# A change to a kernel

A Trainium2 kernel in Tile for eight cores. Each change is traced through the code before it is run; then its result is given, and at the end why.

## The inputs

From the reference program:

~~~python
D_MODEL = 1024
BATCH = 1
SEQ = 256
DEPTH = 1
D_PLE = 256
D_ATTN = D_MODEL // 2
HEAD_DIM = 64
N_ATTN_HEADS = D_ATTN // HEAD_DIM
D_POOL = D_MODEL - D_ATTN
POOL_WINDOWS = (2, 4, 8, 16)
N_POOL_GROUPS = len(POOL_WINDOWS)
POOL_GROUP_DIM = D_POOL // N_POOL_GROUPS
D_MIX = D_ATTN + D_POOL
D_IN_PROJ = 3 * D_ATTN + D_POOL
MOBA_BLOCK = 256
MOBA_TOPK = 3
Q_CHUNK = 64
REL_BUCKETS = 32
REL_MAX_DIST = 128
N_EXPERT_GROUPS = 4
EXPERTS_PER_GROUP = 8
D_EXPERT = 512
TOP_K_INNER = 2
RMS_EPS = 1e-6
kernel_name = "hymba_moba_pool_hiermoe_block"
_drawn_inputs = setup_float32
def setup_float32(seed: int = 0) -> dict:
    key = jax.random.key(0)
    ks = jax.random.split(key, 24)
    f32 = jnp.float32
    nrm = lambda k, shape, s: jax.random.normal(k, shape, f32) * s
    L, G, E = DEPTH, N_EXPERT_GROUPS, EXPERTS_PER_GROUP
    return {
        "x": nrm(ks[0], (BATCH, SEQ, D_MODEL), 1.0),
        "p": nrm(ks[1], (DEPTH, BATCH, SEQ, D_PLE), 1.0),
        "g_mix": 1.0 + nrm(ks[2], (L, D_MODEL), 0.05),
        "w_in": nrm(ks[3], (L, D_MODEL, D_IN_PROJ), D_MODEL ** -0.5),
        "w_pool": nrm(ks[4], (L, N_POOL_GROUPS, POOL_GROUP_DIM, POOL_GROUP_DIM), POOL_GROUP_DIM ** -0.5),
        "pool_scale": 1.0 + nrm(ks[5], (L, D_POOL), 0.1),
        "w_out": nrm(ks[6], (L, D_MIX, D_MODEL), D_MIX ** -0.5),
        "rel_bias": nrm(ks[7], (REL_BUCKETS, N_ATTN_HEADS), 0.5),
        "g_ffn": 1.0 + nrm(ks[8], (L, D_MODEL), 0.05),
        "w_r1": nrm(ks[9], (L, D_MODEL, G), D_MODEL ** -0.5),
        "b_r1": nrm(ks[10], (L, G), 0.01),
        "w_r2": nrm(ks[11], (L, G, D_MODEL, E), D_MODEL ** -0.5),
        "b_r2": nrm(ks[12], (L, G, E), 0.01),
        "w_gate": nrm(ks[13], (L, G, E, D_MODEL, D_EXPERT), D_MODEL ** -0.5),
        "w_up": nrm(ks[14], (L, G, E, D_MODEL, D_EXPERT), D_MODEL ** -0.5),
        "w_down": nrm(ks[15], (L, G, E, D_EXPERT, D_MODEL), D_EXPERT ** -0.5),
        "g_ple": 1.0 + nrm(ks[16], (L, D_MODEL), 0.05),
        "w_ple_proj": nrm(ks[17], (L, D_PLE, D_MODEL), D_PLE ** -0.5),
        "w_ple_gate": nrm(ks[18], (L, D_MODEL, D_MODEL), D_MODEL ** -0.5),
        "g_final": 1.0 + nrm(ks[19], (D_MODEL,), 0.05),
    }
def setup_float32(seed=0):
    import zlib
    import numpy as np
    out = dict(_drawn_inputs(seed))
    spreads = {}
    factors = {'b_r1': 8.0, 'b_r2': 3.13, 'g_ple': 7.163}
    for name, (base, spread) in spreads.items():
        noise = np.random.default_rng([zlib.crc32(name.encode()), seed]).standard_normal(out[name].shape)
        drawn = base * np.exp(spread * noise) if base else spread * noise
        out[name] = __import__('jax').numpy.asarray(drawn.astype(out[name].dtype))
    for name, factor in factors.items():
        out[name] = (out[name] * factor).astype(out[name].dtype)
    return out
def setup_inputs():
    return {k: jnp.asarray(v).astype(jnp.bfloat16) for k, v in setup_float32(0).items()}
~~~

## The kernel

This version passes the check below. Lines that stand in the diff are not repeated here, as marked.

~~~python
from contextlib import ExitStack
import numpy as np
import ml_dtypes
import concourse.bass as bass
import concourse.tile as tile
from concourse import mybir
BF = mybir.dt.bfloat16
F32 = mybir.dt.float32
ALU = mybir.AluOpType
ACT = mybir.ActivationFunctionType
AX = mybir.AxisListType
GROUPS = [list(range(8))]
ALL = ("core_a", "core_b", "hbm")
EPS = 1e-6
NEG = -1e30
CAP = 64
# ... lines 17 to 23 stand in the diff
        "w_gate": (None, None, ALL, None, None),
        "w_up": (None, None, ALL, None, None),
        "w_down": (None, None, ALL, None, None),
    }
def _rel_bucket(n):
    n = np.maximum(n, 0)
    nf = np.maximum(n, 1).astype(np.float32)
    large = 16 + (np.log(nf / np.float32(16)) / np.float32(np.log(8.0)) * 16).astype(np.int32)
# ... lines 32 to 44 stand in the diff
        for to in range(256):
            lo = max(to + 1 - w, 0)
            for ti in range(lo, to + 1):
                band[g, ti // 2, ti % 2, pos(to)] += 1.0 / (to + 1 - lo)
            band[g, to // 2, to % 2, pos(to)] -= 1.0
    p = np.arange(128)
    cb = np.zeros((128, 256), np.float32)
    for b in range(2):
        for a in range(16):
            cb[a::16, 32 * b + 2 * a + b] = 1.0
    cb[:, 64:128] = np.arange(64) - 256
    cb[:, 128:256] = (p[:, None] % 32 == p[None, :] % 32) / 1024.0
    return oh.astype(bf), band.reshape(512, 512).astype(bf), cb.astype(bf)
def kernel(tc, ins, outs):
    nc = tc.nc
    oh_np, band_np, cb_np = _tables()
    oh_d = nc.inline_tensor(oh_np, name="c_onehot")
    band_d = nc.inline_tensor(band_np, name="c_band")
    cb_d = nc.inline_tensor(cb_np, name="c_bf")
    x_d, out_d = ins["x"], outs[0]
    ET = mybir.EngineType
    ET_ALL = [ET.PE, ET.Activation, ET.DVE, ET.SP, ET.Pool]
    with (
        tc.sbuf_pool(name="sb", bufs=1) as sb,
        tc.psum_pool(name="ps", bufs=7) as pp,
        tc.psum_pool(name="ps2", bufs=1) as pp2,
        tc.manual_schedule(engines={ET.PE, ET.Activation, ET.DVE, ET.SP}),
        ExitStack() as es,
    ):
        def T(shape, dt=BF, name=None, tag=None):
            return sb.tile(shape, dt, name=name, tag=tag or name)
        def PS(name, dt=F32):
            n = 512 if dt == F32 else 1024
            return pp.tile([128, n], dt, name=name, tag="ps")
        R1 = T([128, 2, 1024], name="R1")
        H2 = T([128, 2, 1024], name="H2")
# ... lines 81 to 88 stand in the diff
        ident = T([128, 128], name="ident")
# ... lines 90 to 95 stand in the diff
            if len(stream) >= DEPTH:
                tc.add_manual_dep(i.ins, stream[-DEPTH].ins.name, mybir.DependencyInfo(mybir.DependencyClass.Sync, mybir.DependencyReason.DATA))
            stream.append(i)
        grow = T([8, 2, 128], name="grow")
        gp.dma_start(out=grow[:, 0, :], in_=ins["g_mix"][0].rearrange("(k p) -> k p", p=128))
        oh = T([33, 512], name="oh")
        gp.dma_start(out=oh[:], in_=oh_d[:, :])
        xs = T([128, 2, 1024], name="xs")
        xr = x_d[0].rearrange("(p b) d -> p b d", b=2)
        for i in range(4):
            ld(xs[:, :, bass.ts(i, 256)], xr[:, :, bass.ts(i, 256)])
        pid_a = act.partition_id()
        wi = T([128, 8, 4, 64], name="wi")
# ... lines 109 to 129 stand in the diff
            ld(wo[0:64, 0, :], wod[bass.ds(pid_s * 64, 64), :])
# ... lines 131 to 146 stand in the diff
                           ins["w_down"][0, e, 0].rearrange("(f p) d -> p f d", p=128)[:, 2 * h:2 * h + 2, bass.ts(q, 256)])
            for k in range(8):
                for h in range(2):
                    ld(wpg[:, k, bass.ts(h, 512)], ins["w_ple_gate"][0, bass.ts(k, 128), bass.ts(h, 512)])
        relb = T([33, 1], name="relb")
        dve.memset(relb[:], NEG)
        gp.dma_start(out=relb[0:32, :], in_=ins["rel_bias"][:, :])
        gp.dma_start(out=grow[:, 1, :], in_=ins["g_ple"][0].rearrange("(k p) -> k p", p=128))
        cb = T([128, 256], name="cb")
        gp.dma_start(out=cb[:], in_=cb_d[:, :])
        flip = T([128, 128], name="flip")
        gp.affine_select(flip[:], ones[:], pattern=[[1, 128]], compare_op=ALU.is_equal, fill=0.0, base=-127, channel_multiplier=1)
        mhalf = T([128, 2], F32, name="mhalf")
        gp.memset(mhalf[:], -0.5)
        def rsq(out, in_):
            return gp.tensor_tensor(out, in_, mhalf[:, 0:out.shape[-1]], ALU.pow)
        E = [cb[:, 32 * b:32 * b + 32] for b in range(2)]
        iotam = cb[:, 64:128]
        qmat = T([128, 128], F32, name="qmat")
        id8 = T([128, 128], name="id8")
# ... lines 167 to 177 stand in the diff
        for dt in range(8):
# ... lines 179 to 198 stand in the diff
                o = o_ps[h, b] = PS("o_ps")
                mm(o[:], lhsT=id8[:], rhs=xs[:, b, bass.ts(h, 512)], start=True, stop=False)
# ... lines 201 to 218 stand in the diff
        dve.tensor_tensor(kT[:], qk_ps[64:128, 0:256], rsB[64:128, :], ALU.mult)
        vu = T([128, 2, 128], name="vu")
        for b in range(2):
            act.activation(vu[:, b, :], vu_ps[:, 128 * b:128 * b + 128], ACT.Copy, scale=rs1[:, b:b + 1])
        wpl = T([64, 128], name="wpl")
        psc = T([128, 1], name="psc")
        pscf = T([128, 1], F32, name="pscf")
        wr1 = T([128, 8, 4], name="wr1")
        wr2 = T([128, 4, 8, 8], name="wr2")
        gfc = T([128, 8], name="gfc")
        wrg = T([128, 8, 36], F32, name="wrg")
        rbias = T([32, 36], name="rbias")
        g4 = T([4, 2, 256], name="g4")
# ... lines 232 to 238 stand in the diff
            gp.dma_start(out=psc[:], in_=ins["pool_scale"][0].rearrange("(p o) -> p o", o=1), allow_slow_non_contiguous=True)
            gp.tensor_copy(qmat[:], cb[:, 128:256])
            gp.dma_start(out=wr1[:], in_=ins["w_r1"][0].rearrange("(p k) g -> p k g", p=128))
            gp.dma_start(out=wr2[:], in_=ins["w_r2"][0].rearrange("g (p k) e -> p g k e", p=128))
            gp.dma_start(out=gfc[:], in_=ins["g_ffn"][0].rearrange("(p k) -> p k", p=128))
            gp.tensor_copy(pscf[:], psc[:])
            gp.dma_start(out=rbias[:, 0:4], in_=ins["b_r1"][0:1, :].broadcast_to([32, 4]))
            gp.dma_start(out=rbias[:, 4:36], in_=ins["b_r2"][0].rearrange("(o g) e -> o (g e)", o=1).broadcast_to([32, 32]))
            gp.dma_start(out=g4[:, 0, :], in_=ins["g_ffn"][0].rearrange("(j c) -> j c", j=4))
            gp.dma_start(out=g4[:, 1, :], in_=ins["g_final"].rearrange("(j c) -> j c", j=4))
            gp.affine_select(sel[:], ones[0:4, :], pattern=[[1, 128]], compare_op=ALU.is_ge, fill=0.0, base=0, channel_multiplier=-32)
            gp.affine_select(sel[:], sel[:], pattern=[[-1, 128]], compare_op=ALU.is_ge, fill=0.0, base=31, channel_multiplier=32)
            gp.affine_select(ltri[:], ones[:], pattern=[[1, 128]], compare_op=ALU.is_gt, fill=0.0, base=0, channel_multiplier=-1)
# ... lines 252 to 259 stand in the diff
                mm(s_ps[bq][:, 128 * bk:128 * bk + 128], lhsT=qT[:, 128 * bq:128 * bq + 128],
                   rhs=kT[:, 128 * bk:128 * bk + 128], start=True, stop=False)
                mm(s_ps[bq][:, 128 * bk:128 * bk + 128], lhsT=flip[:], rhs=toes[bq][bk], start=False, stop=True)
        pl_ps = PS("pl_ps")
# ... lines 264 to 275 stand in the diff
            pe = T([128, 256], name=f"pe{bq}")
# ... lines 277 to 299 stand in the diff
            mm(a_ps[0:64, 0:256], lhsT=vu[:, bk, 0:64], rhs=PT[:, bk, :], start=bk == 0, stop=bk == 1)
        aT = T([64, 256], name="aT")
        dve.tensor_copy(aT[:], a_ps[0:64, 0:256])
        for h in range(2):
            for b in range(2):
                mm(o_ps[h, b][:], lhsT=aT[:, bass.ts(b, 128)], rhs=wo[0:64, 0, bass.ts(h, 512)], start=False, stop=True)
                eng = act.copy if b == 0 else dve.tensor_copy
                eng(P1[:, b, bass.ts(h, 512)], o_ps[h, b][:])
        for h in range(2):
            n = cc.remote_dma_broadcast_einops(R1[:, :, bass.ts(h, 512)], P1[:, :, bass.ts(h, 512)], remote_sem=sem_r1[h],
                                               rearrange="R (S a) b f -> S (R a) b f", sizes={"a": 16})
            cc.wait_inc(sem_r1[h], n, acquire=[R1[:, :, bass.ts(h, 512)]])
        gp_ps = PS("gp_ps", BF)
        nc.tensor.transpose(gp_ps[:, 0:8], grow[:, 1, :], ident[0:8, 0:8])
        dve.tensor_copy(gcf[:, 8:16], gp_ps[:, 0:8])
        gf_ps = PS("gf_ps")
        mm(gf_ps[:], lhsT=sel[:], rhs=g4[:].rearrange("j a c -> j (a c)"), start=True, stop=True)
        act.copy(gff[:].rearrange("p a c -> p (a c)"), gf_ps[:])
        x1_ps = [PS("x1_ps"), PS("x1_ps")]
        x1 = T([128, 256], F32, name="x1")
        ss2 = T([128, 1], F32, name="ss2")
        x1Tr_ps = PS("x1Tr_ps")
        R1s = R1[:].rearrange("p b (m k) -> p b k m", k=8)
        for h in range(2):
            for j in range(2 * h, 2 * h + 2):
                for b in range(2):
                    mm(x1_ps[h][32 * j:32 * j + 32, 0:256], lhsT=E[b], rhs=R1[:, b, bass.ts(j, 256)], start=b == 0, stop=b == 1)
            hs = slice(64 * h, 64 * h + 64)
            act.activation(junk[hs, 0:256], x1_ps[h][hs, 0:256], ACT.Square, accum_out=ss2[hs, :])
        for k in range(8):
            for b in range(2):
                mm(x1Tr_ps[:, bass.ts(k, 32)], lhsT=R1s[:, b, k, :], rhs=E[b], start=b == 0, stop=b == 1)
        x1Tr = T([128, 8, 32], F32, name="x1Tr")
        dve.tensor_copy(x1Tr[:].rearrange("p k t -> p (k t)"), x1Tr_ps[:, 0:256])
        lg_ps = PS("lg_ps")
        ssq = PS("ssq")
        mm(ssq[:, 0:1], lhsT=qmat[:], rhs=ss2[:], start=True, stop=True)
        for k in range(8):
            mm(lg_ps[0:32, 0:36], lhsT=x1Tr[:, k, :], rhs=wrg[:, k, :], start=k == 0, stop=k == 7)
        x1T_ps = PS("x1T_ps")
# ... lines 340 to 357 stand in the diff
        dve.tensor_reduce(nm1[:], lg[:, 0:4], AX.X, ALU.max, negate=True)
        e1 = T([32, 4], F32, name="e1")
        s1 = T([32, 1], F32, name="s1")
        act.activation(e1[:], lg[:, 0:4], ACT.Exp, bias=nm1[:], accum_out=s1[:])
        ng = T([32, 4], F32, name="ng")
        dve.tensor_scalar(ng[:], lg[:, 0:4], nm1[:], 0.0, ALU.add, ALU.is_lt)
        lm = T([32, 4, 8], F32, name="lm")
        dve.scalar_tensor_tensor(lm[:], ng[:].unsqueeze(2).broadcast_to([32, 4, 8]), NEG, lg[:, 4:36].rearrange("t (g e) -> t g e", g=4), ALU.mult, ALU.add)
        lmf = lm[:].rearrange("t g e -> t (g e)")
        top = T([32, 8], F32, name="top")
        dve.max(top[:], lmf)
        dm = T([32, 32], F32, name="dm")
# ... lines 370 to 375 stand in the diff
        den2 = T([32, 1], F32, name="den2")
        dve.scalar_tensor_tensor(exm[:], lmf, top[:, 1:2], ex[:], ALU.is_ge, ALU.mult, accum_out=den2[:])
        rd2 = T([32, 1], F32, name="rd2")
        dve.reciprocal(rd2[:], den2[:])
        gt = T([32, 8, 4], F32, name="gt")
# ... lines 381 to 389 stand in the diff
        dve.tensor_scalar(mk[:], G[:], 0.0, None, ALU.is_gt)
        pos_ps = PS("pos_ps")
        mkf = mk[:].rearrange("p b e -> p (b e)")
        mm(pos_ps[:, 0:4], lhsT=ltri[:], rhs=mkf[:, 0:4], start=True, stop=True)
        mm(pos_ps[:, 4:8], lhsT=ltri[:], rhs=mkf[:, 4:8], start=True, stop=False)
        mm(pos_ps[:, 4:8], lhsT=ones[:], rhs=mkf[:, 0:4], start=False, stop=True)
        posm = T([128, 8], F32, name="posm")
        dve.scalar_tensor_tensor(posm[:], mkf, -256.0, pos_ps[:, 0:8], ALU.mult, ALU.add)
        mm(pos_ps[:, 8:12], lhsT=ones[:], rhs=mkf[:, 0:4], start=True, stop=False)
        mm(pos_ps[:, 8:12], lhsT=ones[:], rhs=mkf[:, 4:8], start=False, stop=True)
        gh = T([128, 2, 4], F32, name="gh")
        gp.tensor_scalar(gh[:], G[:], 0.5, None, ALU.mult)
        OH = T([128, 8, CAP], name="OH")
        dve.tensor_tensor(OH[:], iotam.unsqueeze(1).broadcast_to([128, 8, CAP]), posm[:].unsqueeze(2).broadcast_to([128, 8, CAP]), ALU.is_equal)
        Pg = T([128, 8, CAP], name="Pg")
        gp.tensor_tensor(Pg[:], OH[:], gh[:].rearrange("p b e -> p (b e)").unsqueeze(2).broadcast_to([128, 8, CAP]), ALU.mult)
        xtra = T([128, 2, 1024], name="xtra", tag="P1")
        gp.memset(xtra[:], 0.0)
        hd = T([128, 8, 256], name="hd")
        cmax = T([128, 1], F32, name="cmax")
        cnt = T([128, 1], mybir.dt.int32, name="cnt")
        dve.tensor_reduce(cmax[:], pos_ps[:, 8:12], AX.X, ALU.max)
        dve.tensor_copy(cnt[:], cmax[:])
        def dispatch(hd, OH):
            OHb = OH[:].rearrange("p (b e) s -> p b (e s)", b=2)
            for st in range(2):
                for k in range(2):
                    d_ps = PS("d_ps")
                    for i in range(4):
                        for b in range(2):
                            mm(d_ps[:, bass.ts(i, 128)], lhsT=H2[:, b, bass.ts(4 * k + i, 128)], rhs=OHb[:, b, bass.ts(st, 128)], start=b == 0, stop=b == 1)
                    eng = act.copy if k == 0 else dve.tensor_copy
                    eng(hd[:, 4 * k:4 * k + 4, bass.ts(st, 128)], d_ps[:].rearrange("p (i s) -> p i s", i=4))
        def expert(e, hd, hid):
            gu = []
            for w in (wg, wu):
                ps_ = PS("gu_ps")
                gu.append(ps_)
                for dt in range(8):
                    for ft in range(4):
                        mm(ps_[:, 64 * ft:64 * ft + 64], lhsT=w[:, e, dt, bass.ts(ft, 128)], rhs=hd[:, dt, bass.ts(e, 64)],
                           start=dt == 0 and ft == 0, stop=dt == 7 and ft == 3)
            th = T([128, 256], F32, name=f"th{e % 2}")
            act.activation(th[:], gu[0][:, 0:256], ACT.Tanh, scale=0.5)
            tg = T([128, 256], F32, name=f"tg{e % 2}")
            dve.scalar_tensor_tensor(tg[:], th[:], 1.0, gu[0][:, 0:256], ALU.add, ALU.mult)
            dve.tensor_tensor(hid[:, e].rearrange("p f s -> p (f s)"), tg[:], gu[1][:, 0:256], ALU.mult)
        def combine_matrix(C, Pg):
            c_ps = PS("c_ps", BF)
            for st in range(2):
                for b in range(2):
                    nc.tensor.transpose(c_ps[:, 256 * st + 128 * b:256 * st + 128 * b + 128],
                                        Pg[:, 4 * b + 2 * st:4 * b + 2 * st + 2, :].rearrange("p e s -> p (e s)"), ident[:])
            act.copy(C[:].rearrange("p s t -> p (s t)"), c_ps[:, 0:512])
        def down(q, hid, ysb):
            y2_ps = PS("y2_ps")
            for st in range(2):
                for ft in range(4):
                    for ei in range(2):
# ... lines 449 to 455 stand in the diff
                for st in range(2):
                    mm(m_ps[:, bass.ts(b, 256)], lhsT=C[:, st, bass.ts(b, 128)], rhs=ysb[:, st, :], start=st == 0, stop=st == 1)
            return m_ps
        dispatch(hd, OH)
        hid = T([128, 4, 4, CAP], name="hid")
        C = T([128, 2, 256], name="C")
        pj = T([128, 256], name="pj")
        for e in range(4):
# ... lines 464 to 474 stand in the diff
            posx = T([128, npass, 4, 2], F32, name="posx", tag="pe0")
            gx = T([128, npass, 4, 2], F32, name="gx", tag="pe1")
            for r in range(npass):
                dve.tensor_scalar(posx[:, r], posm[:].rearrange("p (b e) -> p e b", b=2), float(-CAP * (r + 1)), None, ALU.add)
                dve.tensor_copy(gx[:, r], gh[:].rearrange("p b e -> p e b"))
            wdx = wu[:, 1].rearrange("p a c -> p (a c)").rearrange("p (f d) -> p f d", f=4)
            with tc.For_i(0, npass, 1) as r, tc.For_i(0, 4, 1) as e:
                act.dma_start(out=wg[:, 0], in_=ins["w_gate"][0, bass.ds(e, 1), 0].rearrange("o (k p) f -> p (o k) f", p=128))
                act.dma_start(out=wu[:, 0], in_=ins["w_up"][0, bass.ds(e, 1), 0].rearrange("o (k p) f -> p (o k) f", p=128))
                act.dma_start(out=wdx, in_=ins["w_down"][0, bass.ds(e, 1), 0].rearrange("o (f p) d -> p (o f) d", p=128))
                OHx = T([128, 2, CAP], name="OHx", tag="dg0")
                Pgx = T([128, 2, CAP], name="Pgx", tag="dg1")
                pe_, ge_ = (t[:, bass.ds(r, 1), bass.ds(e, 1), :].rearrange("p o q b -> p (o q b)").unsqueeze(2).broadcast_to([128, 2, CAP]) for t in (posx, gx))
                dve.tensor_tensor(OHx[:], iotam.unsqueeze(1).broadcast_to([128, 2, CAP]), pe_, ALU.is_equal)
                dve.tensor_tensor(Pgx[:], OHx[:], ge_, ALU.mult)
                d_ps = PS("d_ps")
                for dt in range(8):
                    for b in range(2):
                        mm(d_ps[:, bass.ts(dt, CAP)], lhsT=H2[:, b, bass.ts(dt, 128)], rhs=OHx[:, b, :], start=b == 0, stop=b == 1)
                hdx = T([128, 8, CAP], name="hdx", tag="xtra_hd")
                dve.tensor_copy(hdx[:].rearrange("p k s -> p (k s)"), d_ps[:])
                hidx = T([128, 1, 4, CAP], name="hidx", tag="xtra_hid")
                expert(0, hdx, hidx)
                c_ps = PS("c_ps", BF)
                for b in range(2):
# ... lines 500 to 506 stand in the diff
                        mm(y2_ps[0:64, :], lhsT=hidx[:, 0, ft, :], rhs=wdx[:, ft, bass.ts(h, 512)], start=ft == 0, stop=ft == 3)
                    act.copy(ysx[:, bass.ts(h, 512)], y2_ps[0:64, :])
                for h in range(2):
                    for b in range(2):
                        m_ps = PS("m_ps")
                        mm(m_ps[:], lhsT=Cx[:, bass.ts(b, 128)], rhs=ysx[:, bass.ts(h, 512)], start=True, stop=True)
                        dve.tensor_tensor(xtra[:, b, bass.ts(h, 512)], m_ps[:], xtra[:, b, bass.ts(h, 512)], ALU.add)
        x2 = T([128, 256], F32, name="x2")
        ss3 = T([128, 1], F32, name="ss3")
        x2gT = T([128, 8, 32], name="x2gT")
        def post(q):
            R3 = R3s[q]
            sl = slice(32 * q, 32 * q + 32)
            x2_ps = PS("x2_ps")
            for b in range(2):
                mm(x2_ps[sl, 0:256], lhsT=E[b], rhs=R3[:, b, :], start=b == 0, stop=b == 1)
            x2T_ps = PS("x2T_ps")
            for i in range(2):
                for b in range(2):
                    mm(x2T_ps[:, bass.ts(i, 32)], lhsT=R3[:, b, bass.ts(i, 128)], rhs=E[b], start=b == 0, stop=b == 1)
            dve.tensor_tensor(x2[sl, :], x2_ps[sl, 0:256], x1[sl, :], ALU.add)
            act.activation(junk[sl, 0:256], x2[sl, :], ACT.Square, accum_out=ss3[sl, :])
            for i in range(2):
                dt = 2 * q + i
                dve.scalar_tensor_tensor(x2gT[:, dt, :], x2T_ps[:, bass.ts(i, 32)], gcf[:, 8 + dt:9 + dt], x1g[:, dt, :], ALU.mult, ALU.add)
        gl_ps = pp2.tile([128, 512], F32, name="gl_ps", tag="gl")
# ... lines 533 to 559 stand in the diff
        post(3)
        for dt in range(3, 6):
            gl(dt)
        sp = PS("sp")
        mm(sp[:, 0:1], lhsT=qmat[:], rhs=ss3[:], start=True, stop=True)
        t3 = T([128, 1], F32, name="t3")
        dve.tensor_scalar(t3[:], sp[:, 0:1], EPS, 4.0, ALU.add, ALU.mult)
        rs3 = T([128, 1], F32, name="rs3")
        rsq(rs3[:], t3[:])
        for dt in range(6, 8):
            gl(dt)
        x2p = T([128, 256], name="x2p")
        dve.tensor_tensor(x2p[:], x2[:], pj[:], ALU.add)
        th3 = T([128, 256], name="th3")
        act.activation(th3[:], gl_ps[:, 0:256], ACT.Tanh, scale=rs3[:])
        g3 = T([128, 256], name="g3")
        dve.tensor_tensor(g3[:], th3[:], pj[:], ALU.mult)
        x3 = T([128, 256], name="x3")
        dve.tensor_tensor(x3[:], g3[:], x2p[:], ALU.add)
        x3g = T([128, 256], name="x3g")
        dve.tensor_tensor(x3g[:], x3[:], gfin, ALU.mult)
        ss4 = T([128, 1], F32, name="ss4")
        act.activation(junk[:, 0:256], x3[:], ACT.Square, accum_out=ss4[:])
        sp4 = PS("sp4")
        mm(sp4[:, 0:1], lhsT=qmat[:], rhs=ss4[:], start=True, stop=True)
        t4 = T([128, 1], F32, name="t4")
        dve.tensor_scalar(t4[:], sp4[:, 0:1], EPS, None, ALU.add)
        rs4 = T([128, 1], F32, name="rs4")
        rsq(rs4[:], t4[:])
        ob = T([128, 256], name="ob")
        dve.tensor_scalar(ob[:], x3g[:], rs4[:], None, ALU.mult)
        for j in range(4):
            n = cc.remote_dma_broadcast_einops(OA[32 * j:32 * j + 32], ob[32 * j:32 * j + 32, :], remote_sem=sem_oa[j], repeat="R p f -> S p R f")
            cc.wait_inc(sem_oa[j], n, acquire=[OA[32 * j:32 * j + 32]])
        for j in range(4):
            eng = nc.sync if j % 2 == 0 else nc.scalar
            eng.dma_start(out=out_d[0].rearrange("(r t) d -> t r d", t=32)[:, :, bass.ts(j, 256)], in_=OA[32 * j:32 * j + 32, :, :])
~~~

## The check

Each version is built for the chip and then run in the instruction-level simulator with its race detector on. The run must end, and the outputs must be finite and agree with the reference within bounds. A version can fail by a data race, a semaphore race, a deadlock, NaN or inf, wrong values, a read of memory that it has not written, or a refusal by the build. The simulator fills memory that was never written with NaN and refuses most reads of bytes that still belong to an earlier tile. Tile gives a tile its slot at its first write; tiles of one tag take their slots in the order in which the code first writes them, while other ready work may be reordered; a deadlock over slots is found when the kernel is built.

## Change 1, to the kernel above

~~~diff
--- before.py
+++ after.py
@@ -17,7 +17,7 @@
 DEPTH = 6
 def input_shard_spec():
     return {
-        "p": (None, None, ALL, None),
+        "w_ple_proj": (None, None, ALL),
         "w_pool": (None, ("core_a", "core_b"), "hbm", None),
         "pool_scale": (None, ("core_a", "core_b")),
         "rel_bias": (None, ALL),
@@ -32,13 +32,11 @@
     return np.where(n < 16, n, np.minimum(large, 31))
 def _tables():
     bf = ml_dtypes.bfloat16
-    oh = np.zeros((33, 2, 256), np.float32)
-    for k, off in enumerate((0, 1)):
-        dist = 2 * (127 - np.arange(256)) + off
-        bk = _rel_bucket(dist)
-        for i in range(256):
-            oh[bk[i] if dist[i] >= 0 else 32, k, i] = 1.0
-    oh = oh.reshape(33, 512)
+    oh = np.zeros((33, 512), np.float32)
+    dist = 255 - np.arange(512)
+    bk = _rel_bucket(dist)
+    for n in range(512):
+        oh[bk[n] if dist[n] >= 0 else 32, n] = 1.0
     band = np.zeros((4, 128, 2, 256), np.float32)
     pos = lambda tok: (tok % 2) * 128 + tok // 2
     for g, w in enumerate((2, 4, 8, 16)):
@@ -81,8 +79,9 @@
         G = T([128, 2, 4], F32, name="G")
         R3s = [T([128, 2, 256], name=f"R3{q}") for q in range(4)]
         OA = T([128, 8, 256], name="OA")
-        cc = es.enter_context(tc.collective(replica_groups=GROUPS, shared_outs=[t[:] for t in (R1, H2, G, *R3s, OA)], sems=12))
-        sem_r1, sem_h2, sem_g, sem_r3, sem_oa = cc.sems[0:2], cc.sems[2], cc.sems[3], cc.sems[4:8], cc.sems[8:12]
+        PR = T([16, 2, 8, 128], name="PR")
+        cc = es.enter_context(tc.collective(replica_groups=GROUPS, shared_outs=[t[:] for t in (R1, H2, G, *R3s, OA, PR)], sems=13))
+        sem_r1, sem_h2, sem_g, sem_r3, sem_oa, sem_pr = cc.sems[0:2], cc.sems[2], cc.sems[3], cc.sems[4:8], cc.sems[8:12], cc.sems[12]
         mm, act, dve, gp = nc.tensor.matmul, nc.scalar, nc.vector, nc.gpsimd
         ones = T([128, 128], name="ones")
         dve.memset(ones[:], 1.0)
@@ -90,6 +89,15 @@
         gp.affine_select(ident[:], ones[:], pattern=[[1, 128]], compare_op=ALU.is_equal, fill=0.0, base=0, channel_multiplier=-1)
         onesf = T([128, 128], F32, name="onesf")
         gp.memset(onesf[:], 1.0)
+        wz = T([128, 512], name="wz")
+        dve.memset(wz[:], 0.5)
+        warm = T([1, 1], name="warm")
+        act.activation(warm[:], ones[0:1, 0:1], ACT.Exp)
+        def keep_pe_clock(n):
+            f_ps = PS("f_ps")
+            for _ in range(n):
+                mm(f_ps[:], lhsT=ones[:], rhs=wz[:], start=True, stop=True)
+        keep_pe_clock(8)
         stream = []
         def ld(out, in_):
             i = nc.sync.dma_start(out=out, in_=in_)
@@ -109,21 +117,21 @@
         wiv = ins["w_in"][0].rearrange("(k p) (y h c) -> p k y h c", p=128, y=4, h=8)
         for y in range(4):
             act.dma_start(out=wi[:, :, y, :], in_=wiv[:, :, y, bass.ds(pid_a, 1), :].rearrange("p k o c -> p k (o c)"))
+        wg = T([128, 4, 8, 512], name="wg")
+        wu = T([128, 4, 8, 512], name="wu")
+        for dt in range(2):
+            ld(wg[:, 0, dt, :], ins["w_gate"][0, 0, 0, bass.ts(dt, 128), :])
         pid_s = nc.sync.partition_id()
-        warm = T([1, 1], name="warm")
-        act.activation(warm[:], ones[0:1, 0:1], ACT.Exp)
         band = T([128, 2, 256], name="band")
         ld(band[:].rearrange("p b t -> p (b t)"), band_d[bass.ds((pid_s // 2) * 128, 128), :])
         wo = T([128, 2, 1024], name="wo")
         wod = ins["w_out"][0]
         ld(wo[:, 1, 0:512], wod[bass.ds((pid_s // 2) * 128 + 512, 128), 0:512])
         frow = T([1, 512], name="frow")
-        toe0 = T([128, 128], name="toe0")
-        toe1 = T([128, 129], name="toe1")
-        wg = T([128, 4, 8, 512], name="wg")
-        wu = T([128, 4, 8, 512], name="wu")
+        toe = T([128, 258], name="toe")
         wd = T([128, 4, 4, 1024], name="wd")
-        wpp = T([128, 2, 1024], name="wpp")
+        pa = T([128, 2, 256], name="pa")
+        wpc = T([128, 2, 128], name="wpc")
         wpg = T([128, 8, 1024], name="wpg")
         def stream_weights():
             ld(wo[:, 1, 512:1024], wod[bass.ds((pid_s // 2) * 128 + 512, 128), 512:1024])
@@ -131,16 +139,16 @@
             for e in range(4):
                 for w, nm in ((wg, "w_gate"), (wu, "w_up")):
                     for dt in range(8):
-                        if w is wg and e == 0 and dt == 5:
-                            for t, o in ((toe0, 0), (toe1, 256)):
-                                fa = frow[:]
-                                nc.sync.dma_start(out=t[:], in_=bass.AP(fa.tensor, fa.offset + o, [fa.ap[0], [1, 128], [1, t.shape[1]]]))
+                        if w is wg and e == 0 and dt < 2:
+                            continue
+                        if w is wg and e == 0 and dt == 4:
+                            fa = frow[:]
+                            nc.sync.dma_start(out=toe[:], in_=bass.AP(fa.tensor, fa.offset, [fa.ap[0], [2, 128], [1, 258]]))
+                        if w is wu and e == 0 and dt == 0:
+                            ld(pa[:], ins["p"][0, 0].rearrange("(p b) d -> p b d", b=2))
+                            ld(wpc[:], ins["w_ple_proj"][0].rearrange("(p k) c -> p k c", k=2))
                         ld(w[:, e, dt, :], ins[nm][0, e, 0, bass.ts(dt, 128), :])
             for q in range(4):
-                if q == 2:
-                    for k in range(2):
-                        for h in range(2):
-                            ld(wpp[:, k, bass.ts(h, 512)], ins["w_ple_proj"][0, bass.ts(k, 128), bass.ts(h, 512)])
                 for e in range(4):
                     for h in range(2):
                         ld(wd[:, e, 2 * h:2 * h + 2, bass.ts(q, 256)],
@@ -167,11 +175,14 @@
         dve.tensor_scalar(id8[:], ident[:], 0.125, None, ALU.mult)
         ss1 = T([128, 2, 2], F32, name="ss1")
         junk = T([128, 512], name="junk")
+        junk2 = T([128, 512], name="junk2")
         hT = T([128, 8, 256], name="hT")
         gcf = T([128, 16], F32, name="gcf")
         rs1 = T([128, 2], F32, name="rs1")
         tmp1 = T([128, 2], F32, name="tmp1")
         rsd = T([128, 2, 128], F32, name="rsd")
+        for b in range(2):
+            dve.scalar_tensor_tensor(junk2[:], xs[:, b, 0:512], 1.0 / 1024, xs[:, b, 0:512], ALU.mult, ALU.mult, accum_out=ss1[:, b, 0:1])
         gt_ps = PS("gt_ps", BF)
         nc.tensor.transpose(gt_ps[:, 0:8], grow[:, 0, :], ident[0:8, 0:8])
         dve.tensor_copy(gcf[:, 0:8], gt_ps[:, 0:8])
@@ -179,20 +190,28 @@
             tp = PS("tp", BF)
             for b in range(2):
                 nc.tensor.transpose(tp[:, 128 * b:128 * b + 128], xs[:, b, bass.ts(dt, 128)], ident[:])
-            if dt % 4 == 3:
-                h = dt // 4
+            if dt == 3:
+                fps = PS("fps")
+                mm(fps[0:1, :], lhsT=relb[:], rhs=oh[:], start=True, stop=True)
+                act.copy(frow[:], fps[0:1, :])
+            if dt == 7:
                 for b in range(2):
-                    act.activation(junk[:], xs[:, b, bass.ts(h, 512)], ACT.Square, scale=1.0 / 32, accum_out=ss1[:, b, h:h + 1])
-            if dt == 7:
+                    act.activation(junk[:], xs[:, b, 512:1024], ACT.Square, scale=1.0 / 32, accum_out=ss1[:, b, 1:2])
+            if dt in (1, 3):
                 act.activation(hT[:, dt, :], tp[:, 0:256], ACT.Copy, scale=gcf[:, dt:dt + 1])
             else:
                 dve.tensor_scalar(hT[:, dt, :], tp[:, 0:256], gcf[:, dt:dt + 1], None, ALU.mult)
         dve.scalar_tensor_tensor(tmp1[:], ss1[:, :, 0], EPS, ss1[:, :, 1], ALU.add, ALU.add)
         pow1 = rsq(rs1[:], tmp1[:])
-        fps = PS("fps")
-        mm(fps[0:1, :], lhsT=relb[:], rhs=oh[:], start=True, stop=True)
-        act.copy(frow[:], fps[0:1, :])
         stream_weights()
+        qk_ps = PS("qk_ps")
+        for dt in range(8):
+            mm(qk_ps[:, 0:256], lhsT=wi[:, dt, 0:2, :].rearrange("p y c -> p (y c)"), rhs=hT[:, dt, :], start=dt == 0, stop=dt == 7)
+        vu_ps = PS("vu_ps")
+        for b in range(2):
+            for dt in range(8):
+                mm(vu_ps[:, 128 * b:128 * b + 128], lhsT=hT[:, dt, 128 * b:128 * b + 128],
+                   rhs=wi[:, dt, 2:4, :].rearrange("p y c -> p (y c)"), start=dt == 0, stop=dt == 7)
         o_ps = {}
         for h in range(2):
             for b in range(2):
@@ -201,18 +220,9 @@
         rsB_ps = PS("rsB_ps")
         for b in range(2):
             dve.tensor_scalar(rsd[:, b, :], ident[:], rs1[:, b:b + 1], None, ALU.mult)
-        qk_ps = PS("qk_ps")
-        for dt in range(8):
-            mm(qk_ps[:, 0:256], lhsT=wi[:, dt, 0:2, :].rearrange("p y c -> p (y c)"), rhs=hT[:, dt, :], start=dt == 0, stop=dt == 7)
-        for b in range(2):
             mm(rsB_ps[:, 128 * b:128 * b + 128], lhsT=onesf[:], rhs=rsd[:, b, :], start=True, stop=True)
         rsB = T([128, 256], F32, name="rsB")
         act.copy(rsB[:], rsB_ps[:, 0:256])
-        vu_ps = PS("vu_ps")
-        for b in range(2):
-            for dt in range(8):
-                mm(vu_ps[:, 128 * b:128 * b + 128], lhsT=hT[:, dt, 128 * b:128 * b + 128],
-                   rhs=wi[:, dt, 2:4, :].rearrange("p y c -> p (y c)"), start=dt == 0, stop=dt == 7)
         qT = T([64, 256], name="qT")
         kT = T([64, 256], name="kT")
         dve.scalar_tensor_tensor(qT[:], qk_ps[0:64, 0:256], 0.125, rsB[0:64, :], ALU.mult, ALU.mult)
@@ -232,7 +242,6 @@
         sel = T([4, 128], name="sel")
         gff = T([128, 2, 256], name="gff")
         gfr, gfin = gff[:, 0, :], gff[:, 1, :]
-        pown = T([32, 256], name="pown")
         ltri = T([128, 128], name="ltri")
         with tc.issue_after(pow1.ins):
             gp.dma_start(out=wpl[:], in_=ins["w_pool"][0, 0])
@@ -252,8 +261,8 @@
             gp.tensor_tensor(wrg[:, :, 0:4], wr1[:], gfc[:].unsqueeze(2).broadcast_to([128, 8, 4]), ALU.mult)
             for g in range(4):
                 gp.tensor_tensor(wrg[:, :, 4 + 8 * g:12 + 8 * g], wr2[:, g], gfc[:].unsqueeze(2).broadcast_to([128, 8, 8]), ALU.mult)
-            gp.dma_start(out=pown[:], in_=ins["p"][0, 0])
-        toes = ((toe0[:], toe1[:, 1:129]), (toe1[:, 0:128], toe0[:]))
+        toev = toe[:].rearrange("p (j two) -> p two j", two=2)
+        toes = ((toev[:, 1, 0:128], toev[:, 0, 1:129]), (toev[:, 0, 0:128], toev[:, 1, 0:128]))
         s_ps = [PS("s_ps"), PS("s_ps")]
         for bq in range(2):
             for bk in range(2):
@@ -264,12 +273,9 @@
         for b in range(2):
             mm(pl_ps[0:64, 0:256], lhsT=vu[:, b, 64:128], rhs=band[:, b, :], start=b == 0, stop=b == 1)
         plT = T([64, 256], name="plT")
-        act.copy(plT[:], pl_ps[0:64, 0:256])
         y_ps = PS("y_ps")
-        mm(y_ps[:, 0:256], lhsT=wpl[:], rhs=plT[:], start=True, stop=True)
         PT = T([128, 2, 256], name="PT")
         yT = T([128, 256], name="yT")
-        pes, dgs = [], []
         for bq in range(2):
             nmax = T([128, 1], F32, name=f"nmax{bq}")
             dve.tensor_reduce(nmax[:], s_ps[bq][:, 0:256], AX.X, ALU.max, negate=True)
@@ -277,23 +283,22 @@
             den = T([128, 1], F32, name=f"den{bq}")
             act.activation(pe[:], s_ps[bq][:, 0:256], ACT.Exp, bias=nmax[:], accum_out=den[:])
             if bq == 0:
-                act.activation(yT[:], y_ps[:, 0:256], ACT.Copy, scale=pscf[:, 0:1])
-            pes.append((pe, den))
-        for bq in range(2):
+                act.copy(plT[:], pl_ps[0:64, 0:256])
             rden = T([128, 1], F32, name=f"rden{bq}")
-            dve.reciprocal(rden[:], pes[bq][1][:])
+            dve.reciprocal(rden[:], den[:])
             dg = T([128, 128], name=f"dg{bq}")
             dve.tensor_scalar(dg[:], ident[:], rden[:], None, ALU.mult)
-            dgs.append(dg)
-        for h in range(2):
-            for b in range(2):
-                mm(o_ps[h, b][:], lhsT=yT[:, bass.ts(b, 128)], rhs=wo[:, 1, bass.ts(h, 512)], start=False, stop=False)
-        for bq in range(2):
             ptp = PS("ptp")
             for bk in range(2):
-                mm(ptp[:, 128 * bk:128 * bk + 128], lhsT=pes[bq][0][:, 128 * bk:128 * bk + 128], rhs=dgs[bq][:], start=True, stop=True)
-            eng = act.copy if bq == 0 else dve.tensor_copy
-            eng(PT[:, :, 128 * bq:128 * bq + 128], ptp[:, 0:256].rearrange("p (k q) -> p k q", k=2))
+                mm(ptp[:, 128 * bk:128 * bk + 128], lhsT=pe[:, 128 * bk:128 * bk + 128], rhs=dg[:], start=True, stop=True)
+            if bq == 0:
+                mm(y_ps[:, 0:256], lhsT=wpl[:], rhs=plT[:], start=True, stop=True)
+            else:
+                act.activation(yT[:], y_ps[:, 0:256], ACT.Copy, scale=pscf[:, 0:1])
+            dve.tensor_copy(PT[:, :, 128 * bq:128 * bq + 128], ptp[:, 0:256].rearrange("p (k q) -> p k q", k=2))
+        for h in range(2):
+            for b in range(2):
+                mm(o_ps[h, b][:], lhsT=yT[:, bass.ts(b, 128)], rhs=wo[:, 1, bass.ts(h, 512)], start=False, stop=False)
         P1 = T([128, 2, 1024], name="P1")
         a_ps = PS("a_ps")
         for bk in range(2):
@@ -340,18 +345,24 @@
         for dt in range(8):
             for b in range(2):
                 mm(x1T_ps[:, bass.ts(dt, 32)], lhsT=R1[:, b, bass.ts(dt, 128)], rhs=E[b], start=b == 0, stop=b == 1)
+        pT_ps = PS("pT_ps", BF)
+        pav = pa[:].rearrange("p b (d k) -> p b k d", k=2)
+        for b in range(2):
+            for k in range(2):
+                nc.tensor.transpose(pT_ps[:, bass.ts(2 * b + k, 128)], pav[:, b, k, :], ident[:])
+        pT = T([128, 4, 128], name="pT")
+        pj_ps = PS("pj_ps")
+        PJ = T([128, 2, 128], name="PJ")
+        keep_pe_clock(5)
+        for b in range(2):
+            for k in range(2):
+                mm(pj_ps[:, bass.ts(b, 128)], lhsT=pT[:, 2 * b + k, :], rhs=wpc[:, k, :], start=k == 0, stop=k == 1)
+        keep_pe_clock(6)
         t2 = T([128, 1], F32, name="t2")
         dve.tensor_scalar(t2[:], ssq[:, 0:1], EPS, None, ALU.add)
         rs2 = T([128, 1], F32, name="rs2")
         rsq(rs2[:], t2[:])
         x1b = T([128, 256], name="x1b")
-        for h in range(2):
-            hs = slice(64 * h, 64 * h + 64)
-            dve.scalar_tensor_tensor(x1b[hs, :], x1_ps[h][hs, 0:256], rs2[hs, :], gff[hs, 0, :], ALU.mult, ALU.mult)
-            for j in range(2 * h, 2 * h + 2):
-                n = cc.remote_dma_broadcast_einops(H2[:, :, bass.ts(j, 256)], x1b[32 * j:32 * j + 32, :], remote_sem=sem_h2,
-                                                   repeat="R (a b) f -> S (R a) b f", sizes={"a": 16, "b": 2})
-        cc.wait_inc(sem_h2, 4 * n, acquire=[H2[:]])
         lg = T([32, 36], F32, name="lg")
         dve.scalar_tensor_tensor(lg[:], lg_ps[0:32, 0:36], rs2[0:32, :], rbias[:], ALU.mult, ALU.add)
         nm1 = T([32, 1], F32, name="nm1")
@@ -370,6 +381,13 @@
         dve.tensor_scalar(dm[:], lmf, top[:, 0:1], None, ALU.subtract)
         ex = T([32, 32], F32, name="ex")
         act.activation(ex[:], dm[:], ACT.Exp)
+        for h in range(2):
+            hs = slice(64 * h, 64 * h + 64)
+            dve.scalar_tensor_tensor(x1b[hs, :], x1_ps[h][hs, 0:256], rs2[hs, :], gff[hs, 0, :], ALU.mult, ALU.mult)
+            for j in range(2 * h, 2 * h + 2):
+                n = cc.remote_dma_broadcast_einops(H2[:, :, bass.ts(j, 256)], x1b[32 * j:32 * j + 32, :], remote_sem=sem_h2,
+                                                   repeat="R (a b) f -> S (R a) b f", sizes={"a": 16, "b": 2})
+        cc.wait_inc(sem_h2, 4 * n, acquire=[H2[:]])
         r1 = T([32, 1], F32, name="r1")
         dve.reciprocal(r1[:], s1[:])
         exm = T([32, 32], F32, name="exm")
@@ -381,9 +399,13 @@
         dve.tensor_scalar(gt[:].rearrange("t e g -> t g e"), exm[:].rearrange("t (g e) -> t g e", g=4), rd2[:], r1[:], ALU.mult, ALU.mult)
         n = cc.remote_dma_broadcast_einops(G[:], gt[:], remote_sem=sem_g, rearrange="R (a b) S g -> S (R a) b g", sizes={"a": 16, "b": 2})
         cc.wait_inc(sem_g, n, acquire=[G[:]])
+        act.copy(pT[:].rearrange("p a t -> p (a t)"), pT_ps[:, 0:512])
+        act.mul(PJ[:].rearrange("p b c -> p (b c)"), pj_ps[:, 0:256], 0.5)
         for h in range(2):
             hs = slice(64 * h, 64 * h + 64)
             act.copy(x1[hs, :], x1_ps[h][hs, 0:256])
+        n = cc.remote_dma_broadcast_einops(PR[:], PJ[:], remote_sem=sem_pr, rearrange="R (S a) b f -> S a b R f", sizes={"a": 16})
+        cc.wait_inc(sem_pr, n, acquire=[PR[:]])
         x1g = T([128, 8, 32], F32, name="x1g")
         dve.tensor_tensor(x1g[:], x1T_ps[:, 0:256].rearrange("p (k t) -> p k t", k=8), gcf[:, 8:16].unsqueeze(2).broadcast_to([128, 8, 32]), ALU.mult)
         mk = T([128, 2, 4], name="mk")
@@ -449,7 +471,7 @@
                         e = 2 * st + ei
                         mm(y2_ps[64 * ei:64 * ei + 64, bass.ts(st, 256)], lhsT=hid[:, e, ft, :],
                            rhs=wd[:, e, ft, bass.ts(q, 256)], start=ft == 0, stop=ft == 3)
-            act.copy(ysb[:].rearrange("p s c -> p (s c)"), y2_ps[:])
+            act.copy(ysb.rearrange("p s c -> p (s c)"), y2_ps[:])
         def to_tokens(C, ysb):
             m_ps = PS("m_ps")
             for b in range(2):
@@ -464,11 +486,6 @@
             expert(e, hd, hid)
             if e == 0:
                 combine_matrix(C, Pg)
-                pT_ps = PS("pT_ps", BF)
-                for k in range(2):
-                    nc.tensor.transpose(pT_ps[:, 32 * k:32 * k + 32], pown[:, bass.ts(k, 128)], ident[0:32, 0:32])
-                pT = T([128, 2, 32], name="pT")
-                dve.tensor_copy(pT[:].rearrange("p k t -> p (k t)"), pT_ps[:, 0:64])
         big = nc.values_load(cnt[0:1, 0:1], engines=ET_ALL, min_val=0, max_val=256)
         npass = 256 // CAP - 1
         with tc.If(big > CAP):
@@ -500,7 +517,7 @@
                     nc.tensor.transpose(c_ps[0:64, bass.ts(b, 128)], Pgx[:, b, :], ident[:])
                 Cx = T([64, 256], name="Cx", tag="xtra_c")
                 act.copy(Cx[:], c_ps[0:64, 0:256])
-                ysx = T([64, 1024], name="ysx", tag="ysb3")
+                ysx = T([64, 1024], name="ysx", tag="hT")
                 for h in range(2):
                     y2_ps = PS("y2_ps")
                     for ft in range(4):
@@ -533,27 +550,31 @@
         def gl(dt):
             for j in range(4):
                 mm(gl_ps[32 * j:32 * j + 32, 0:256], lhsT=x2gT[:, dt, :], rhs=wpg[:, dt, bass.ts(j, 256)], start=dt == 0, stop=dt == 7)
+        ysb = T([128, 4, 2, 256], name="ysb", tag="wi")
+        P3s = T([128, 4, 2, 256], name="P3s", tag="xs")
         def y2(q):
-            ysb = T([128, 2, 256], name=f"ysb{q}")
-            down(q, hid, ysb)
-            return ysb
+            down(q, hid, ysb[:, q])
+            return ysb[:, q]
         def combine(q, ysb):
             m_ps = to_tokens(C, ysb)
-            P3 = T([128, 2, 256], name=f"P3{q}")
-            dve.tensor_tensor(P3[:], m_ps[:].rearrange("p (b c) -> p b c", b=2), xtra[:, :, bass.ts(q, 256)], ALU.add)
-            n = cc.remote_dma_broadcast_einops(R3s[q][:], P3[:], remote_sem=sem_r3[q], rearrange="R (S a) b f -> S (R a) b f", sizes={"a": 16})
+            P3 = P3s[:, q]
+            dve.tensor_tensor(P3, m_ps[:].rearrange("p (b c) -> p b c", b=2), xtra[:, :, bass.ts(q, 256)], ALU.add)
+            n = cc.remote_dma_broadcast_einops(R3s[q][:], P3, remote_sem=sem_r3[q], rearrange="R (S a) b f -> S (R a) b f", sizes={"a": 16})
             cc.wait_inc(sem_r3[q], n, acquire=[R3s[q][:]])
-        combine(0, y2(0))
-        combine(1, y2(1))
+        ys = [y2(0), y2(1)]
+        combine(0, ys[0])
+        ys.append(y2(2))
+        combine(1, ys[1])
         post(0)
-        combine(2, y2(2))
-        post(1)
         pj_ps = PS("pj_ps")
         for j in range(4):
-            for k in range(2):
-                mm(pj_ps[32 * j:32 * j + 32, 0:256], lhsT=pT[:, k, :], rhs=wpp[:, k, bass.ts(j, 256)], start=k == 0, stop=k == 1)
-        act.mul(pj[:], pj_ps[:, 0:256], 0.5)
-        combine(3, y2(3))
+            for b in range(2):
+                mm(pj_ps[32 * j:32 * j + 32, 0:256], lhsT=E[b][0:16, :], rhs=PR[:, b, 2 * j:2 * j + 2, :].rearrange("a r f -> a (r f)"), start=b == 0, stop=b == 1)
+        ys.append(y2(3))
+        act.copy(pj[:], pj_ps[:, 0:256])
+        combine(2, ys[2])
+        post(1)
+        combine(3, ys[3])
         post(2)
         for dt in range(3):
             gl(dt)
~~~

### Trace

1. The diff in order.
 - Spec: `"p"` becomes whole, `"w_ple_proj"` is cut over ALL on its last axis, giving [256, 128] per core.
 - `_tables`: `oh` is rebuilt as one 512-entry distance table.
 - `PR` [16, 2, 8, 128] is added as a shared output, with sems 12 to 13 and `sem_pr = cc.sems[12]`.
 - `wz`, an earlier `warm`, `keep_pe_clock` with `f_ps` (tag "ps").
 - `wg`/`wu` move up with two early loads; `toe`, `pa`, `wpc` replace `toe0`, `toe1`, `wpp`.
 - `stream_weights`: skip of dt < 2, skewed `toe` DMA, loads of `pa` and `wpc`.
 - `junk2`, a DVE sum of squares, `fps` moved to dt == 3, `qk_ps`/`vu_ps` moved before `o_ps`.
 - `pown` removed; softmax loop merged; `y_ps` written after the first `ptp`.
 - `pT_ps`, `pT`, `pj_ps`, `PJ` inserted before `t2`; the H2 broadcast moves after `ex`; `pT` and `PJ` copies and the PR broadcast come after the G broadcast.
 - The old `pT` in the expert loop goes; `ysx` takes tag "hT", `ysb` tag "wi", `P3s` tag "xs"; the tail is reordered.

2. Toeplitz table. `[fa.ap[0], [2, 128], [1, 258]]` reads at most element 2·127 + 257 = 511 of a 512-element `frow`, so it is in bounds. `toe[p, j]` carries distance 255 − 2p − j; `flip` turns row p into q = 127 − p, giving 1 + 2q − j. For bq = bk the slice `toev[:, 1, 0:128]` has j = 2k + 1, distance 2(q − k), right. For (0,1), `toev[:, 0, 1:129]` has j = 2k + 2, distance 2q − (2k + 1), right. For (1,0), j = 2k gives 2q + 1 − 2k, right. `frow` is written by `act.copy(frow[:], ...)` at dt == 3, before `stream_weights()` in the code.

3. Does the skip of early `wg` loads lose a slice? `for dt in range(2): ld(wg[:, 0, dt, :], ...)` writes dt 0 and 1 of e = 0, and the loop writes dt 2 to 7. All eight are written.

4. Sum of squares. DVE writes `ss1[:, b, 0:1]` for columns 0:512 with factor 1/1024; ACT writes `ss1[:, b, 1:2]` for 512:1024 with scale 1/32 squared. `tmp1` adds both plus EPS. Both halves are present under the names read.

5. PSUM slots through attention, seven in all. `qk_ps`, `vu_ps`, four `o_ps`, `rsB_ps` make exactly 7. `s_ps[0]` needs one back: `rsB_ps` frees after `act.copy(rsB[:], ...)`, `qk_ps` after qT and kT, `vu_ps` after the two `vu` activations. None of those needs `s_ps`. Then four `o_ps`, two `s_ps` and `pl_ps` are 7. `ptp` of bq 0 is first written before `y_ps`; it gets a slot after exp 0 (`s_ps[0]`) or the `plT` copy. ACT runs exp 0, plT, exp 1, yT; DVE runs nmax 0, rden 0, dg 0, PT copy 0, nmax 1. Each waits only on earlier work, so no cycle forms here.

6. PSUM around the router. Live after `x1T_ps`: two `x1_ps`, `lg_ps`, `ssq`, `x1T_ps`, with `x1Tr_ps` freed by its DVE copy. `pT_ps` is the sixth, `f_ps` the seventh; `f_ps` has no reader and goes back after its last matmul, so `pj_ps` can follow. The second `f_ps` needs another slot: `ssq` is released by `dve.tensor_scalar(t2[:], ssq[:, 0:1], ...)`, whose inputs PE has already produced. That wait ends.

7. Operands of the new projection. `pav` splits 256 features as (d k), k = 2, and `wpc` is loaded "(p k) c -> p k c", k = 2, so feature 2p + k meets on both sides. The transposes write `pT_ps` [128, 4·128] bf16, inside the 1024-element bank tile. Shapes agree: lhsT [128, 128], rhs [128, 128].

8. Who writes `pT` before its first read? The lines in order are `pT = T([128, 4, 128], name="pT")`, then `keep_pe_clock(5)`, then `mm(pj_ps[:, bass.ts(b, 128)], lhsT=pT[:, 2 * b + k, :], rhs=wpc[:, k, :], ...)`. The transposes write `pT_ps`, the PSUM tile, not `pT`. The only line writing `pT` is `act.copy(pT[:].rearrange("p a t -> p (a t)"), pT_ps[:, 0:512])`, and it comes after the matmuls, past lg, the top-2, the H2 send and the G send. The hunk holding the read is printed whole, so no line hides a copy between.

9. Could an earlier tile stand in? `PT` (capital P) is another tile under tag "PT". The former `pT` in the `e == 0` branch is removed and lay later anyway. `sb` has bufs=1 and tag "pT" belongs to this tile alone, so no older contents exist under that tag.

10. Could scheduling place the copy first? Dependencies are recorded as the instructions are traced: the matmul, traced first, has no writer of `pT` to wait for, while the later `act.copy` is a write after that read and must wait for the matmul. So the recorded order is the reverse of the intended dataflow. The PE is also in `manual_schedule`. For b = 0, k = 0 the matmul reads `pT[:, 0, :]`, and likewise for 1, 2 and 3: all four slices are unwritten. A tile gets its slot at first write, so at this read `pT` has not even been given one. Whichever bytes are touched, they are never written or belong to another tile.

11. Remaining places. `PJ` is written by `act.mul` before its send, so that name is in order, though `pj_ps` already holds the bad product. `PR[:, b, 2 * j:2 * j + 2, :]` is 256 columns, and `E[b][0:16, :]` selects token 2a + b, as `cb[a::16, ...]` gives. `cc.wait_inc(sem_pr, n, ...)` uses its own semaphore.

12. Tag reuse: `wi`, `xs` and `hT` each hold 2048 bf16 per partition; `ysb` and `P3s` need 2048, `ysx` 1024. Their last readers precede the new first writes. Dropping `wpp` (4 KiB) and the separate ysb and P3 tiles outweighs PR (4 KiB), `wz`, `junk2`, `pa`, `wpc`, `pT` and `PJ`, so space is not under pressure.

13. Weighing. The one fault found is certain on every schedule: the projection matmuls read `pT` before its only writer. It precedes any numeric consequence (NaN through `PJ`, `PR`, `pj`). A builder refusal for reading an unplaced tile is a lesser possibility. The forecast is a failure by a read of never-written memory.

Verdict before the run: it reads memory that it has not written, or goes out of bounds (chance of passing: 3 in 100).

### Result

The version read memory that it had not written, or went out of bounds.

~~~text
concourse.bass_interp.WorkerFailure: Worker process crashed during simulation: 1 (exit code 1), 2 (exit code 1), 3 (exit code 1), 4 (exit code 1), 5 (exit code 1), 6 (exit code 1), 7 (exit code 1), 8 (exit code 1)
Worker 1 raised RuntimeError: Attempt to read data for sbuf tensor pT_567 (id: 82) accessed memory that's uninitialized
(The other workers' errors are in this exception's `raised`, and on stderr.)
~~~

## Trying a fix

Steps 8 and 10 found this fault. The message's `pT_567` (id: 82) is the SBUF tile `pT`, reported uninitialized by worker 1; all eight workers crashed. A repair must supply the copy from `pT_ps` before the first `pj_ps` matmul.

~~~diff
--- before.py
+++ after.py
@@ -354,4 +354,5 @@
         pj_ps = PS("pj_ps")
         PJ = T([128, 2, 128], name="PJ")
+        act.copy(pT[:].rearrange("p a t -> p (a t)"), pT_ps[:, 0:512])
         keep_pe_clock(5)
         for b in range(2):
@@ -400,5 +401,4 @@
         n = cc.remote_dma_broadcast_einops(G[:], gt[:], remote_sem=sem_g, rearrange="R (a b) S g -> S (R a) b g", sizes={"a": 16, "b": 2})
         cc.wait_inc(sem_g, n, acquire=[G[:]])
-        act.copy(pT[:].rearrange("p a t -> p (a t)"), pT_ps[:, 0:512])
         act.mul(PJ[:].rearrange("p b c -> p (b c)"), pj_ps[:, 0:256], 0.5)
         for h in range(2):
~~~

The copy now follows the four transposes and writes all 512 columns of `pT` before any matmul reads them. It needs nothing from the later router work, so ACT cannot form a cycle there. It also frees `pT_ps` before `pj_ps`; at most seven PSUM slots are needed and no SBUF is added. The residual risk is a fault hidden behind the crash, in the `PR` exchange or the reused tags, but their shapes and orders agree. Chance of passing: 88 in 100.

The patched version passed the check.

The run confirms that the patch cures the fault: the copy into `pT` now precedes its readers, and no second fault showed. The patched version was not run on a chip. It gives up the change's late place for this copy on ACT, which now stands ahead of the router's two Exp activations. Moving the `pj_ps` matmuls below the old copy was another place to mend; that order is untested.

## Why change 1 failed

The rule comes from the code and the message: Tile orders a read only behind writes traced before it, and a write traced later waits for that read. The kernel before change 1 copied `pT_ps` to `pT` in the `e == 0` branch, ahead of the `pj_ps` matmuls.

On a chip the matmuls would likewise run ahead of the copy, so leftover SBUF bytes would pass through `PJ` and `PR` into `pj`: likely wrong values.

The trace in hindsight. The forecast was right. Step 8 decided it by asking who writes `pT` and finding one later writer; step 10 ruled out that scheduling could reverse the order.

The run does not settle step 10's "at this read `pT` has not even been given one": the build finished, and the simulator named the tile `pT`, but the message does not tell when the tile got its slot. Of the two cases step 10 left open, the message reports memory never written, not bytes that belong to another tile.

The recounted numbers hold: element 511 in step 2, 7 banks in step 5 and as the limit in step 6, 2048 elements in step 12. The build accepted the slots and the space, and the patched version's pass shows that no second fault lay behind the first in this check.

To carry over. When a change moves the write of a tile and its reads separately, as here the evacuation copy and the matmuls, check that every part a read covers is written by lines traced before that read; Tile makes a later write wait for the read instead of feeding it.
